# A change to a kernel

A Trainium2 kernel in Tile for eight cores. Each change is traced through the code before it is run; then its result is given, and at the end why.

## The inputs

From the reference program:

~~~python
D_MODEL = 2048
BATCH = 1
SEQ = 512
DEPTH = 1
MEM_LEN = 256
HEAD_DIM = 128
N_CONV_GROUPS = 4
CONV_W = N_CONV_GROUPS * HEAD_DIM
CONV_K = 31
N_FOX_HEADS = 8
FOX_W = N_FOX_HEADS * HEAD_DIM
N_MEM_HEADS = 4
MEM_W = N_MEM_HEADS * HEAD_DIM
MIX_W = CONV_W + FOX_W + MEM_W
Q_BLOCK = 128
EPS = 1e-6
FORGET_BIAS_INIT = 2.0
SPLITS = (
    CONV_W,
    2 * CONV_W,
    3 * CONV_W,
    3 * CONV_W + FOX_W,
    3 * CONV_W + 2 * FOX_W,
    3 * CONV_W + 3 * FOX_W,
    3 * CONV_W + 3 * FOX_W + N_FOX_HEADS,
    3 * CONV_W + 4 * FOX_W + N_FOX_HEADS,
    3 * CONV_W + 4 * FOX_W + N_FOX_HEADS + MEM_W,
)
D_IN = 3 * CONV_W + 4 * FOX_W + N_FOX_HEADS + 2 * MEM_W
kernel_name = "hybrid_conformer_fox_memory_layer"
_drawn_inputs = setup_float32
def setup_float32(seed: int = 0) -> dict:
    key = jax.random.key(0)
    ks = jax.random.split(key, 16)
    n = jax.random.normal
    f32 = jnp.float32
    return {
        "x": n(ks[0], (BATCH, SEQ, D_MODEL), f32),
        "mem": n(ks[1], (BATCH, MEM_LEN, D_MODEL), f32),
        "norm_g": 1.0 + 0.05 * n(ks[2], (DEPTH, D_MODEL), f32),
        "mem_norm_g": 1.0 + 0.05 * n(ks[3], (DEPTH, D_MODEL), f32),
        "w_in": n(ks[4], (DEPTH, D_MODEL, D_IN), f32) * D_MODEL ** -0.5,
        "b_f": FORGET_BIAS_INIT + 0.1 * n(ks[5], (DEPTH, N_FOX_HEADS), f32),
        "conv_w": n(ks[6], (DEPTH, CONV_K, CONV_W), f32) * CONV_K ** -0.5,
        "conv_b": 0.02 * n(ks[7], (DEPTH, CONV_W), f32),
        "conv_ln_g": 1.0 + 0.05 * n(ks[8], (DEPTH, CONV_W), f32),
        "conv_ln_b": 0.02 * n(ks[9], (DEPTH, CONV_W), f32),
        "w_conv_pw": n(ks[10], (DEPTH, CONV_W, CONV_W), f32) * CONV_W ** -0.5,
        "w_mem_kv": n(ks[11], (DEPTH, D_MODEL, 2 * MEM_W), f32) * D_MODEL ** -0.5,
        "w_out": n(ks[12], (DEPTH, MIX_W, D_MODEL), f32) * MIX_W ** -0.5,
        "final_g": 1.0 + 0.05 * n(ks[13], (D_MODEL,), f32),
    }
def setup_float32(seed=0):
    import zlib
    import numpy as np
    out = dict(_drawn_inputs(seed))
    spreads = {}
    factors = {'norm_g': 2.746,
     'mem_norm_g': 8.0,
     'b_f': 52.72,
     'conv_b': 7.977,
     'conv_ln_g': 5.575,
     'conv_ln_b': 36.416}
    for name, (base, spread) in spreads.items():
        noise = np.random.default_rng([zlib.crc32(name.encode()), seed]).standard_normal(out[name].shape)
        drawn = base * np.exp(spread * noise) if base else spread * noise
        out[name] = __import__('jax').numpy.asarray(drawn.astype(out[name].dtype))
    for name, factor in factors.items():
        out[name] = (out[name] * factor).astype(out[name].dtype)
    return out
def setup_inputs():
    return {k: jnp.asarray(v).astype(jnp.bfloat16) for k, v in setup_float32(0).items()}
~~~

## The kernel

This version passes the check below.

~~~python
from concourse import mybir
import concourse.bass as bass
from concourse.libnrt import PhysicalAddress, get_dma_mask_from_physical, logical_to_physical_core_id
BF = mybir.dt.bfloat16
F32 = mybir.dt.float32
I32 = mybir.dt.int32
ALU = mybir.AluOpType
ACTF = mybir.ActivationFunctionType
AX = mybir.AxisListType
ET = mybir.EngineType
EPS = 1e-6
AXES = ("core_a", "core_b", "hbm")
GROUPS = [list(range(8))]
D = 2048
NEG = -1e30
QSCALE = 128.0 ** -0.5
def input_shard_spec():
    return {
        "x": (None, None, AXES),
        "mem": (None, None, AXES),
        "norm_g": (None, AXES),
        "mem_norm_g": (None, AXES),
        "conv_w": (None, None, AXES),
        "conv_b": (None, AXES),
        "w_mem_kv": (None, None, AXES),
        "w_out": (None, None, AXES),
        "final_g": (AXES,),
    }
def kernel(tc, ins, outs):
    nc = tc.nc
    out = outs[0]
    V, A, P, T, SP = nc.vector, nc.scalar, nc.gpsimd, nc.tensor, nc.sync
    SYNC = mybir.DependencyInfo(mybir.DependencyClass.Sync, mybir.DependencyReason.DATA)
    with (
        tc.sbuf_pool(name="sb", bufs=1) as sb,
        tc.sbuf_pool(name="wk", bufs=2) as wk,
        tc.psum_pool(name="pp", bufs=2) as pp,
        tc.psum_pool(name="pm", bufs=4) as pm,
        tc.psum_pool(name="pz", bufs=1) as pz,
        tc.manual_schedule(engines={ET.PE, ET.DVE, ET.Activation}),
    ):
        def st(shape, dt, name):
            return sb.tile(shape, dt, name=name, tag=name)
        def pmt(shape, dt, name):
            return pm.tile(shape, dt, name=name, tag="pm")
        xT = [st([128, 8, 512], BF, f"xT{i}") for i in range(2)]
        s_all = st([128, 8, 6], F32, "s_all")
        memT = [st([128, 8, 256], BF, f"memT{i}") for i in range(2)]
        u_all = st([128, 4, 64], BF, "u_all")
        cg_all = st([128, 4, 64], BF, "cg_all")
        kv_all = st([128, 8, 256], BF, "kv_all")
        mq_all = st([128, 8, 64], BF, "mq_all")
        yf_all = [st([128, 8, 128], BF, f"yf_all{i}") for i in range(4)]
        yc_all = st([128, 4, 8, 64], BF, "yc_all")
        ym_all = st([128, 4, 8, 64], BF, "ym_all")
        z_all = [st([128, 8, 258], BF, f"z_all{b}") for b in range(4)]
        shared = [*xT, s_all, *memT, u_all, cg_all, kv_all, mq_all, *yf_all, yc_all, ym_all, *z_all]
        xr = st([128, 4, 256], BF, "xr")
        SP.dma_start(out=xr[:], in_=ins["x"][0, :, :].rearrange("(b p) c -> p b c", p=128))
        gg = st([128, 4], BF, "gg")
        A.dma_start(out=gg[:, 0:2], in_=ins["norm_g"][0, :].rearrange("(k p) -> p k", p=128))
        mr = st([128, 2, 256], BF, "mr")
        A.dma_start(out=mr[:], in_=ins["mem"][0, :, :].rearrange("(b p) c -> p b c", p=128))
        pid = SP.partition_id()
        w_in = ins["w_in"]
        late, late2, late3 = [], [], []
        def wslice(dst, col, n):
            return SP.dma_start(out=dst, in_=w_in[0, :, bass.ds(col, n)].rearrange("(j p) c -> p j c", p=128))
        def wt(n, name):
            return st([128, 16, n], BF, name)
        w_ab, w_q, w_k, w_v = wt(128, "w_ab"), wt(128, "w_q"), wt(128, "w_k"), wt(130, "w_v")
        w_cg, w_kv, w_mq, w_fg = wt(64, "w_cg"), wt(128, "w_kv"), wt(128, "w_mq"), wt(128, "w_fg")
        w_o = wt(256, "w_o")
        w_pw = st([128, 4, 512], BF, "w_pw")
        cw = st([16, 128], BF, "cw")
        gf = st([128, 256], BF, "gf")
        bf_t = st([128, 1], BF, "bf_t")
        cb_t = st([64, 1], BF, "cb_t")
        lng = st([128, 8], BF, "lng")
        V.memset(cw[:], 0.0)
        cwf = ins["conv_w"][:].flatten()
        wslice(w_ab[:, :, 0:64], pid * 64, 64)
        wslice(w_ab[:, :, 64:128], pid * 64 + 512, 64)
        late.append(wslice(w_q[:], pid * 128 + 1536, 128))
        late.append(wslice(w_k[:], pid * 128 + 2560, 128))
        late.append(wslice(w_v[:, :, 128:129], pid + 4608, 1))
        late.append(wslice(w_v[:, :, 0:128], pid * 128 + 3584, 128))
        late.append(SP.dma_start(out=bf_t[:], in_=ins["b_f"][0:1, bass.ds(pid, 1)].to_broadcast([128, 1])))
        late2.append(SP.dma_start(out=w_kv[:], in_=ins["w_mem_kv"][0, :, :].rearrange("(j p) c -> p j c", p=128)))
        late2.append(wslice(w_cg[:], pid * 64 + 1024, 64))
        late2.append(wslice(w_mq[:], pid * 128 + 5640, 128))
        late2.append(SP.dma_start(out=w_pw[:], in_=ins["w_conv_pw"][0, :, :].rearrange("(p c) o -> p c o", c=4)))
        late3.append(wslice(w_fg[:], pid * 128 + 4616, 128))
        late3.append(SP.dma_start(out=w_o[:, 0:4, :], in_=ins["w_out"][0, 0:512, :].rearrange("(p r) c -> p r c", r=4)))
        late3.append(SP.dma_start(out=w_o[:, 4:16, :], in_=ins["w_out"][0, 512:2048, :].rearrange("(j p) c -> p j c", p=128)))
        def after(group, ev, why):
            for i in group:
                tc.add_manual_dep(i.ins, ev.ins.name, SYNC, reason=why)
        ident = st([128, 128], BF, "ident")
        P.memset(ident[:], 0.0)
        P.affine_select(out=ident[:], in_=ident[:], pattern=[[-1, 128]], compare_op=ALU.not_equal,
                        fill=1.0, base=0, channel_multiplier=1)
        P.dma_start(out=cw[0:15, :], in_=cwf[0:1920].rearrange("(j c) -> j c", c=128))
        P.dma_start(out=cw[15:16, 0:64], in_=cwf[1920:1984].rearrange("(j c) -> j c", c=64))
        P.dma_start(out=gg[:, 2:4], in_=ins["mem_norm_g"][0, :].rearrange("(k p) -> p k", p=128))
        cmask = st([128, 128], BF, "cmask")
        P.memset(cmask[:], 0.0)
        P.affine_select(out=cmask[:], in_=cmask[:], pattern=[[-1, 128]], compare_op=ALU.is_ge,
                        fill=NEG, base=0, channel_multiplier=1)
        P.dma_start(out=cb_t[:], in_=ins["conv_b"][0, :].rearrange("(c o) -> c o", o=1))
        P.dma_start(out=lng[:, 0:4], in_=ins["conv_ln_g"][0, :].rearrange("(p c) -> p c", c=4))
        P.dma_start(out=lng[:, 4:8], in_=ins["conv_ln_b"][0, :].rearrange("(p c) -> p c", c=4))
        P.dma_start(out=gf[:], in_=ins["final_g"][:].rearrange("(o c) -> o c", o=1).to_broadcast([128, 256]))
        onesf = st([128, 128], F32, "onesf")
        V.memset(onesf[:], 1.0)
        mhalf = st([128, 6], F32, "mhalf")
        V.memset(mhalf[:], -0.5)
        warm = st([128, 1], F32, "warm")
        A.activation(warm[:], onesf[:, 0:1], ACTF.Tanh)
        U2 = st([128, 544], BF, "U2")
        V.memset(U2[:], 0.0)
        ones_m = st([128, 128], BF, "ones_m")
        V.memset(ones_m[:], 1.0)
        ones32 = st([1, 512], F32, "ones32")
        V.memset(ones32[:], 1.0)
        id32 = st([128, 128], F32, "id32")
        V.tensor_copy(id32[:], ident[:])
        e2 = st([128, 64], BF, "e2")
        V.tensor_copy(e2[0:64, :], ident[0:64, 0:64])
        V.tensor_copy(e2[64:128, :], ident[64:128, 64:128])
        gT = st([128, 4], F32, "gT")
        V.tensor_copy(gT[:, 0:2], gg[:, 0:2])
        with tc.collective(replica_groups=GROUPS, shared_outs=[t[:] for t in shared], sems=len(shared)) as cc:
            sems = list(cc.sems)
            def bcast(dst, src, **kw):
                sem = sems.pop(0)
                inc = cc.remote_dma_broadcast_einops(dst, src, remote_sem=sem, **kw)
                cc.wait_inc(sem, inc, acquire=[dst])
            ROWS = dict(rearrange="R (a b) (S f) -> S (R a) b f", sizes={"a": 16, "b": 4, "f": 64})
            ssq = st([128, 6], F32, "ssq")
            sqj = st([128, 256], BF, "sqj")
            for b in range(4):
                A.activation(sqj[:], xr[:, b, :], ACTF.Square, accum_out=ssq[:, b:b + 1])
            xg = [st([128, 4, 128], BF, f"xg{kk}") for kk in range(2)]
            for kk in range(2):
                ps_t = pmt([128, 4, 128], BF, f"ps_t{kk}")
                for b in range(4):
                    T.transpose(ps_t[:, b, :], xr[:, b, kk * 128:(kk + 1) * 128], ident[:])
                V.tensor_scalar(xg[kk][:], ps_t[:], gT[:, kk:kk + 1], None, ALU.mult)
            sqk = st([128, 256], BF, "sqk")
            for b in range(2):
                ev = V.tensor_tensor_reduce(out=sqk[:], in0=mr[:, b, :], in1=mr[:, b, :], scale=1.0, scalar=0.0,
                                            op0=ALU.mult, op1=ALU.add, accum_out=ssq[:, 4 + b:5 + b])
            for kk in range(2):
                bcast(xT[kk][:], xg[kk][:].rearrange("p b f -> p (b f)"), repeat="R p f -> S p R f")
                if kk == 0:
                    bcast(s_all[:].bitcast(I32), ssq[:].bitcast(I32), repeat="R p f -> S p R f")
            after(late, ev, "x goes first")
            ps_mt = pmt([128, 2, 256], BF, "ps_mt")
            for kk in range(2):
                for b in range(2):
                    T.transpose(ps_mt[:, kk, b * 128:(b + 1) * 128], mr[:, b, kk * 128:(kk + 1) * 128], ident[:])
            ps_wm = pmt([128, 512], F32, "ps_wm")
            for i in range(11):
                T.matmul(ps_wm[:], lhsT=ones_m[:], rhs=U2[:, 0:512], start=True, stop=True)
            ps_cw = pmt([128, 16], BF, "ps_cw")
            T.transpose(ps_cw[:], cw[:], ident[0:16, 0:16])
            V.tensor_copy(gT[:, 2:4], gg[:, 2:4])
            rc = st([128, 6], F32, "rc")
            V.reduce_sum(rc[:], s_all[:].rearrange("p r f -> p f r"), axis=AX.X)
            V.tensor_scalar(rc[:], rc[:], 1.0 / D, EPS, ALU.mult, ALU.add)
            P.tensor_tensor(out=rc[:], in0=rc[:], in1=mhalf[:], op=ALU.pow)
            dg = st([128, 6, 128], F32, "dg")
            for b in range(6):
                V.tensor_scalar(dg[:, b, :], id32[:], rc[:, b:b + 1], None, ALU.mult)
            mg = [st([128, 256], BF, f"mg{kk}") for kk in range(2)]
            for kk in range(2):
                V.tensor_scalar(mg[kk][:], ps_mt[:, kk, :], gT[:, 2 + kk:3 + kk], None, ALU.mult)
                bcast(memT[kk][:], mg[kk][:], repeat="R p f -> S p R f")
            for b in range(4):
                P.memset(z_all[b][:, 1:8, :].bitcast(I32), 0)
            cwT = st([128, 16], F32, "cwT")
            V.tensor_copy(cwT[:], ps_cw[:])
            taps = st([128, 16, 64], BF, "taps")
            V.tensor_tensor(out=taps[:], in0=e2[:].unsqueeze(1).to_broadcast([128, 16, 64]),
                            in1=cwT[:].unsqueeze(2).to_broadcast([128, 16, 64]), op=ALU.mult)
            def mm(ps, w, src, lo, hi):
                for i in range(lo, hi):
                    kk, r = i // 8, i % 8
                    T.matmul(ps, lhsT=w[:, 2 * r + kk, :], rhs=src[kk][:, r, :], start=(i == 0), stop=(i == 15))
            def proj(w, name, lo=0, hi=16, ps=None):
                if ps is None:
                    ps = pp.tile([128, 512], F32, name=name, tag="pp")
                mm(ps[:], w, xT, lo, hi)
                return ps
            ps_ab = proj(w_ab, "ps_ab", 0, 8)
            ps_R = pmt([128, 512], F32, "ps_R")
            T.matmul(ps_R[:], lhsT=onesf[:], rhs=dg[:, 0:4, :].rearrange("p b f -> p (b f)"), start=True, stop=True)
            R = st([128, 512], F32, "R")
            A.activation(R[:], ps_R[:], ACTF.Copy)
            ps_Rm = pmt([128, 256], F32, "ps_Rm")
            T.matmul(ps_Rm[:], lhsT=onesf[:], rhs=dg[:, 4:6, :].rearrange("p b f -> p (b f)"), start=True, stop=True)
            Rm = st([128, 256], F32, "Rm")
            A.activation(Rm[:], ps_Rm[:], ACTF.Copy)
            proj(w_ab, "ps_ab", 8, 16, ps_ab)
            ab = wk.tile([128, 512], F32, name="ab", tag="g")
            V.tensor_tensor(out=ab[64:128, :], in0=ps_ab[64:128, :], in1=R[64:128, :], op=ALU.mult)
            th = wk.tile([64, 512], F32, name="th", tag="t")
            A.activation(th[:], ab[64:128, :], ACTF.Tanh, scale=0.5)
            V.tensor_tensor(out=ab[0:64, :], in0=ps_ab[0:64, :], in1=R[0:64, :], op=ALU.mult)
            V.scalar_tensor_tensor(out=U2[0:64, 30:542], in0=th[:], scalar=1.0, in1=ab[0:64, :], op0=ALU.add, op1=ALU.mult)
            V.tensor_copy(U2[64:128, 29:541], U2[0:64, 30:542])
            ps = proj(w_q, "ps_q")
            qT = st([128, 512], BF, "qT")
            V.scalar_tensor_tensor(out=qT[:], in0=ps[:], scalar=QSCALE, in1=R[:], op0=ALU.mult, op1=ALU.mult)
            ps_c = pmt([128, 256], F32, "ps_c")
            for jj in range(16):
                for h in range(2):
                    T.matmul(ps_c[h * 64:(h + 1) * 64, :], lhsT=taps[:, jj, :], rhs=U2[:, 2 * jj + h * 256:2 * jj + h * 256 + 256],
                             start=(jj == 0), stop=(jj == 15))
            cb32 = st([64, 1], F32, "cb32")
            V.tensor_copy(cb32[:], cb_t[:])
            u_c = st([64, 512], BF, "u_c")
            for h in range(2):
                ev = V.tensor_scalar(u_c[:, h * 256:(h + 1) * 256], ps_c[h * 64:(h + 1) * 64, :], 0.5, cb32[:, 0:1], ALU.mult, ALU.add)
            bcast(u_all[:], u_c[:], **ROWS)
            after(late2, ev, "u goes first")
            ps = proj(w_k, "ps_k")
            kT = st([128, 512], BF, "kT")
            V.tensor_tensor(out=kT[:], in0=ps[:], in1=R[:], op=ALU.mult)
            v_sb = st([128, 4, 128], BF, "v_sb")
            fz = st([128, 4], F32, "fz")
            bf32 = st([128, 1], F32, "bf32")
            V.tensor_copy(bf32[:], bf_t[:])
            ln32 = st([128, 8], F32, "ln32")
            V.tensor_copy(ln32[:], lng[:])
            ps_v = [pz.tile([128, 2, 129], F32, name=f"ps_v{hb}", tag=f"pz{hb}") for hb in range(2)]
            def vproj(b):
                for i in range(16):
                    kk, r = i // 8, i % 8
                    T.matmul(ps_v[b // 2][:, b % 2, :], lhsT=xT[kk][:, r, b * 128:(b + 1) * 128],
                             rhs=w_v[:, 2 * r + kk, 0:129], start=(i == 0), stop=(i == 15))
            vproj(0)
            vproj(1)
            ps_m = pmt([128, 128], F32, "ps_m")
            for c in range(4):
                T.matmul(ps_m[:, 0:64], lhsT=ones_m[:], rhs=u_all[:, c, :], start=(c == 0), stop=(c == 3))
            for b in range(2):
                A.activation(v_sb[:, b, :], ps_v[0][:, b, 0:128], ACTF.Copy, scale=rc[:, b:b + 1])
            V.tensor_tensor(out=fz[:, 0:2], in0=ps_v[0][:, :, 128], in1=rc[:, 0:2], op=ALU.mult)
            ud = st([128, 4, 64], F32, "ud")
            mu = st([128, 64], F32, "mu")
            usq = st([128, 4, 64], BF, "usq")
            V.tensor_scalar(mu[:], ps_m[:, 0:64], -1.0 / 512, None, ALU.mult)
            V.tensor_tensor(out=ud[:], in0=u_all[:], in1=mu[:].unsqueeze(1).to_broadcast([128, 4, 64]), op=ALU.add)
            V.tensor_tensor(out=usq[:], in0=ud[:], in1=ud[:], op=ALU.mult)
            vproj(2)
            vproj(3)
            for c in range(4):
                T.matmul(ps_m[:, 64:128], lhsT=ones_m[:], rhs=usq[:, c, :], start=(c == 0), stop=(c == 3))
            V.tensor_tensor(out=fz[:, 2:4], in0=ps_v[1][:, :, 128], in1=rc[:, 2:4], op=ALU.mult)
            V.tensor_scalar(fz[:], fz[:], bf32[:, 0:1], None, ALU.add)
            na = st([128, 4], F32, "na")
            V.scalar_tensor_tensor(out=na[:], in0=fz[:], scalar=-1.0, in1=fz[:], op0=ALU.mult, op1=ALU.min)
            rv = st([128, 64], F32, "rv")
            V.tensor_scalar(rv[:], ps_m[:, 64:128], 1.0 / 512, EPS, ALU.mult, ALU.add)
            ee = st([128, 4], F32, "ee")
            A.activation(ee[:], na[:], ACTF.Exp)
            ln = st([128, 4], F32, "ln")
            A.activation(ln[:], ee[:], ACTF.Ln, bias=1.0)
            A.activation(rv[:], rv[:], ACTF.Ln)
            for b in range(2, 4):
                A.activation(v_sb[:, b, :], ps_v[1][:, b - 2, 0:128], ACTF.Copy, scale=rc[:, b:b + 1])
            A.activation(rv[:], rv[:], ACTF.Exp, scale=-0.5)
            lf = st([128, 4], F32, "lf")
            V.scalar_tensor_tensor(out=lf[:], in0=fz[:], scalar=0.0, in1=ln[:], op0=ALU.min, op1=ALU.subtract)
            ps_kv = pp.tile([128, 256], F32, name="ps_kv", tag="pp")
            mm(ps_kv[:], w_kv, memT, 0, 16)
            ps_f = pmt([1, 512], F32, "ps_f")
            for b in range(4):
                T.transpose(ps_f[:, b * 128:(b + 1) * 128], lf[:, b:b + 1], id32[:])
            kv = st([128, 256], BF, "kv")
            ev = V.tensor_tensor(out=kv[:], in0=ps_kv[:], in1=Rm[:], op=ALU.mult)
            bcast(kv_all[:], kv[:], repeat="R p f -> S p R f")
            after(late3, ev, "keys go first")
            crow = st([1, 512], F32, "crow")
            V.tensor_tensor_scan(out=crow[:], data0=ones32[:], data1=ps_f[:], initial=0.0, op0=ALU.mult, op1=ALU.add)
            ps_cg = pp.tile([128, 256], F32, name="ps_cg", tag="pp")
            for i in range(16):
                kk, r = i // 8, i % 8
                for h in range(2):
                    T.matmul(ps_cg[h * 64:(h + 1) * 64, :], lhsT=w_cg[:, 2 * r + kk, :], rhs=xT[kk][:, r, h * 256:(h + 1) * 256],
                             start=(i == 0), stop=(i == 15))
            cbc = st([128, 512], F32, "cbc")
            P.partition_broadcast(cbc[:], crow[:])
            cg = st([64, 512], BF, "cg")
            for h in range(2):
                V.tensor_tensor(out=cg[:, h * 256:(h + 1) * 256], in0=ps_cg[h * 64:(h + 1) * 64, :],
                                in1=R[h * 64:(h + 1) * 64, h * 256:(h + 1) * 256], op=ALU.mult)
            bcast(cg_all[:], cg[:], **ROWS)
            V.tensor_tensor(out=ud[:], in0=ud[:], in1=rv[:].unsqueeze(1).to_broadcast([128, 4, 64]), op=ALU.mult)
            V.tensor_tensor(out=ud[:], in0=ud[:], in1=ln32[:, 0:4].unsqueeze(2).to_broadcast([128, 4, 64]), op=ALU.mult)
            V.tensor_tensor(out=ud[:], in0=ud[:], in1=ln32[:, 4:8].unsqueeze(2).to_broadcast([128, 4, 64]), op=ALU.add)
            ut = st([128, 4, 64], F32, "ut")
            A.activation(ut[:], ud[:], ACTF.Tanh, scale=0.5)
            us = st([128, 4, 64], BF, "us")
            PT = st([128, 4, 512], BF, "PT")
            nm = st([128, 4], F32, "nm")
            rl = st([128, 4], F32, "rl")
            pes = [None] * 4
            def scores(qb):
                n = (qb + 1) * 128
                ps_s = pmt([128, 512], F32, f"ps_s{qb}")
                T.matmul(ps_s[:, 0:n], lhsT=qT[:, qb * 128:n], rhs=kT[:, 0:n], start=True, stop=False)
                T.matmul(ps_s[:, qb * 128:n], lhsT=ident[:], rhs=cmask[:], start=False, stop=True)
                s_sb = wk.tile([128, 512], F32, name="s_sb", tag="s_sb", bufs=4)
                V.tensor_tensor_reduce(out=s_sb[:, 0:n], in0=ps_s[:, 0:n], in1=cbc[:, 0:n], scale=1.0, scalar=-3.0e38,
                                       op0=ALU.subtract, op1=ALU.max, accum_out=nm[:, qb:qb + 1])
                V.tensor_scalar(nm[:, qb:qb + 1], nm[:, qb:qb + 1], -1.0, None, ALU.mult)
                pe = wk.tile([128, 512], BF, name="pe", tag="pe", bufs=4)
                A.activation(pe[:, 0:n], s_sb[:, 0:n], ACTF.Exp, bias=nm[:, qb:qb + 1], accum_out=rl[:, qb:qb + 1])
                pes[qb] = pe
            def normp(qb):
                n = (qb + 1) * 128
                V.reciprocal(rl[:, qb:qb + 1], rl[:, qb:qb + 1])
                V.tensor_scalar(pes[qb][:, 0:n], pes[qb][:, 0:n], rl[:, qb:qb + 1], 0.5, ALU.mult, ALU.mult)
            def probsT(qb):
                n = (qb + 1) * 128
                ps_p = pmt([128, 4, 128], BF, f"ps_p{qb}")
                for kb in range(qb + 1):
                    T.transpose(ps_p[:, kb, :], pes[qb][:, kb * 128:(kb + 1) * 128], ident[:])
                V.tensor_copy(PT[:, 0:qb + 1, qb * 128:n], ps_p[:, 0:qb + 1, :])
            def rgate(src, name):
                t = st([128, 4, 64], F32, "t" + name)
                A.activation(t[:], src, ACTF.Tanh, scale=0.5)
                s_ = st([128, 4, 64], F32, "s" + name)
                V.scalar_tensor_tensor(out=s_[:], in0=t[:], scalar=1.0, in1=src, op0=ALU.add, op1=ALU.mult)
                return s_
            ps = proj(w_mq, "ps_mq", 0, 8)
            V.scalar_tensor_tensor(out=us[:], in0=ut[:], scalar=1.0, in1=ud[:], op0=ALU.add, op1=ALU.mult)
            scores(0)
            scores(1)
            proj(w_mq, "ps_mq", 8, 16, ps)
            mq = st([128, 512], BF, "mq")
            V.tensor_tensor(out=mq[:], in0=ps[:], in1=R[:], op=ALU.mult)
            bcast(mq_all[:], mq[:], rearrange="R p (S f) -> S p R f", sizes={"f": 64})
            scores(2)
            scores(3)
            normp(0)
            normp(1)
            mv = st([128, 2, 4, 128], BF, "mv")
            ps_vt = pz.tile([128, 2, 4, 128], BF, name="ps_vt", tag="pz0")
            for mb in range(2):
                for h in range(4):
                    T.transpose(ps_vt[:, mb, h, :], kv_all[:, 4 + h, mb * 128:(mb + 1) * 128], ident[:])
            ps_w = pz.tile([128, 4, 64], F32, name="ps_w", tag="pz1")
            for co in range(4):
                for ci in range(4):
                    T.matmul(ps_w[:, co, :], lhsT=w_pw[:, ci, co::4], rhs=us[:, ci, :], start=(ci == 0), stop=(ci == 3))
            ps = proj(w_fg, "ps_fg", 0, 2)
            nm2 = st([128, 2], F32, "nm2")
            rl2 = st([128, 2], F32, "rl2")
            pe2 = st([128, 2, 256], BF, "pe2")
            PTm = st([128, 2, 2, 128], BF, "PTm")
            ps_ms = pmt([128, 2, 256], F32, "ps_ms")
            for h in range(4):
                t = h % 2
                T.matmul(ps_ms[t * 64:(t + 1) * 64, h // 2, :], lhsT=mq_all[:, h, :], rhs=kv_all[:, h, :], start=True, stop=True)
            V.reduce_max(nm2[:], ps_ms[:], axis=AX.X)
            V.tensor_scalar(nm2[:], nm2[:], -QSCALE, None, ALU.mult)
            for i in range(2):
                A.activation(pe2[:, i, :], ps_ms[:, i, :], ACTF.Exp, scale=QSCALE, bias=nm2[:, i:i + 1], accum_out=rl2[:, i:i + 1])
            normp(2)
            normp(3)
            proj(w_fg, "ps_fg", 2, 7, ps)
            probsT(0)
            probsT(1)
            V.reciprocal(rl2[:], rl2[:])
            for i in range(2):
                V.tensor_scalar(pe2[:, i, :], pe2[:, i, :], rl2[:, i:i + 1], 0.5, ALU.mult, ALU.mult)
            A.activation(mv[:], ps_vt[:], ACTF.Copy)
            proj(w_fg, "ps_fg", 7, 10, ps)
            probsT(2)
            probsT(3)
            sgc = rgate(cg_all[:], "gc")
            y_c = st([128, 4, 64], BF, "y_c")
            V.scalar_tensor_tensor(out=y_c[:], in0=ps_w[:], scalar=0.25, in1=sgc[:], op0=ALU.mult, op1=ALU.mult)
            bcast(yc_all[:], y_c[:], repeat="R p c f -> S p c R f")
            proj(w_fg, "ps_fg", 10, 13, ps)
            ps_mp = pmt([128, 2, 2, 128], BF, "ps_mp")
            for i in range(2):
                for mb in range(2):
                    T.transpose(ps_mp[:, mb, i, :], pe2[:, i, mb * 128:(mb + 1) * 128], ident[:])
            A.activation(PTm[:], ps_mp[:], ACTF.Copy)
            sgm = rgate(mq_all[:, 4:8, :], "gm")
            proj(w_fg, "ps_fg", 13, 16, ps)
            fg = wk.tile([128, 512], F32, name="fg", tag="g")
            ft = wk.tile([128, 512], F32, name="ft", tag="t")
            for h in range(2):
                sl = slice(h * 256, (h + 1) * 256)
                V.tensor_tensor(out=fg[:, sl], in0=ps[:, sl], in1=R[:, sl], op=ALU.mult)
                A.activation(ft[:, sl], fg[:, sl], ACTF.Tanh, scale=0.5)
            ps_o = pmt([128, 512], F32, "ps_o")
            y_f = st([128, 512], BF, "y_f")
            for qb in range(4):
                sl = slice(qb * 128, (qb + 1) * 128)
                for kb in range(qb + 1):
                    T.matmul(ps_o[:, sl], lhsT=v_sb[:, kb, :], rhs=PT[:, kb, sl], start=(kb == 0), stop=(kb == qb))
            ps_om = pmt([128, 4, 64], F32, "ps_om")
            for h in range(4):
                for mb in range(2):
                    T.matmul(ps_om[:, h, :], lhsT=mv[:, mb, h, :], rhs=PTm[:, mb, h // 2, (h % 2) * 64:(h % 2) * 64 + 64],
                             start=(mb == 0), stop=(mb == 1))
            y_m = st([128, 4, 64], BF, "y_m")
            ps_z = [pz.tile([128, 256], F32, name=f"ps_z{i}", tag=f"pz{i}") if i < 2 else
                    pp.tile([128, 256], F32, name=f"ps_z{i}", tag="pp") for i in range(4)]
            def zrow(b, src, base, first, last):
                for c in range(4):
                    T.matmul(ps_z[b][:], lhsT=src[:, c, 2 * b:2 * b + 2, :].rearrange("p r f -> p (r f)"),
                             rhs=w_o[:, base + c, :], start=(first and c == 0), stop=(last and c == 3))
            def zres(b):
                T.matmul(ps_z[b][:], lhsT=ident[:], rhs=xr[:, b, :], start=True, stop=False)
            zres(0)
            zrow(0, yc_all, 0, False, False)
            zres(1)
            zrow(1, yc_all, 0, False, False)
            zres(2)
            zrow(2, yc_all, 0, False, False)
            for h in range(2):
                sl = slice(h * 256, (h + 1) * 256)
                V.tensor_tensor(out=fg[:, sl], in0=fg[:, sl], in1=ps_o[:, sl], op=ALU.mult)
                if h == 0:
                    V.tensor_tensor(out=y_m[:], in0=ps_om[:], in1=sgm[:], op=ALU.mult)
                    bcast(ym_all[:], y_m[:], repeat="R p c f -> S p c R f")
            for qb in range(4):
                sl = slice(qb * 128, (qb + 1) * 128)
                V.scalar_tensor_tensor(out=y_f[:, sl], in0=ft[:, sl], scalar=1.0, in1=fg[:, sl], op0=ALU.add, op1=ALU.mult)
                bcast(yf_all[qb][:], y_f[:, sl], repeat="R p f -> S p R f")
            A.activation(warm[:], onesf[:, 0:1], ACTF.Sqrt)
            zres(3)
            zrow(3, yc_all, 0, False, False)
            def zfox(b):
                for r in range(8):
                    T.matmul(ps_z[b][:], lhsT=yf_all[b][:, r, :], rhs=w_o[:, 4 + r, :], start=False, stop=(r == 7))
            def zout(b):
                zj = wk.tile([128, 256], BF, name="zj", tag="zj")
                A.activation(zj[:], ps_z[b][:], ACTF.Square, accum_out=z_all[b][:, 0, 256:258].bitcast(F32))
                V.tensor_tensor(out=z_all[b][:, 0, 0:256], in0=ps_z[b][:], in1=gf[:], op=ALU.mult)
            zsem = [sems.pop(0) for _ in range(4)]
            epst = st([128, 1], F32, "epst")
            V.memset(epst[:], EPS)
            def block(b):
                zrow(b, ym_all, 12, False, False)
                zfox(b)
                zout(b)
                for arm in tc.SwitchCoreId([ET.Pool], n=256):
                    rank = arm.logical % 8
                    base = arm.logical - rank
                    phys = [logical_to_physical_core_id(base + r, arm.node_id_4 & 1, trn_type="TRN2") for r in range(8)]
                    masks = [get_dma_mask_from_physical(p, phys[0]) for p in phys]
                    to = PhysicalAddress.from_phys(phys[0])
                    if rank == 0:
                        cc.wait_inc(zsem[b], sum(m.bit_count() for m in masks[1:]), acquire=[z_all[b][:]])
                    else:
                        cc.remote_dma(z_all[b][:, rank, :].bitcast(I32), z_all[b][:, 0, :].bitcast(I32), remote_sem=zsem[b],
                                      pid=to.pnc, routing_id=to.rid, dma_engine_mask=masks[rank])
            obs, sds = [], []
            def scale(b):
                s1 = wk.tile([128, 1], F32, name="s1", tag="s1", bufs=4)
                V.reduce_sum(s1[:], z_all[b][:, :, 256:258].bitcast(F32).rearrange("p r o -> p (r o)"), axis=AX.X)
                A.activation(s1[:], s1[:], ACTF.Sqrt, scale=1.0 / D, bias=epst[:])
                sds.append(s1)
            def final(b):
                V.reciprocal(sds[b][:], sds[b][:])
                ob = wk.tile([128, 8, 256], BF, name="ob", tag="ob", bufs=4)
                V.tensor_scalar(ob[:], z_all[b][:, :, 0:256], sds[b][:, 0:1], None, ALU.mult)
                obs.append(ob)
            block(0)
            block(1)
            scale(0)
            final(0)
            block(2)
            scale(1)
            final(1)
            block(3)
            scale(2)
            final(2)
            scale(3)
            final(3)
            with tc.If(pid == 0):
                for b in range(4):
                    SP.dma_start(out=out[0, b * 128:(b + 1) * 128, :], in_=obs[b][:].rearrange("p r c -> p (r c)"))
~~~

## The check

Each version is built for the chip and then run in the instruction-level simulator with its race detector on. The run must end, and the outputs must be finite and agree with the reference within bounds. A version can fail by a data race, a semaphore race, a deadlock, NaN or inf, wrong values, a read of memory that it has not written, or a refusal by the build. The simulator fills memory that was never written with NaN and refuses most reads of bytes that still belong to an earlier tile. Tile gives a tile its slot at its first write; tiles of one tag take their slots in the order in which the code first writes them, while other ready work may be reordered; a deadlock over slots is found when the kernel is built. The race detector takes semaphore waits and drains, with what follows from them, as order. Queue order serves between TensorE's matmuls and transposes, except in the row-tile case below; on another engine it does not order a compute instruction's write after an earlier compute instruction's read, whatever the distance. It also counts as data races, when nothing orders them, two engines on one PSUM bank and 32-partition quadrant, reads included; two matmuls from different row tiles of one tiling mode into one bank and quadrant; and two Pool instructions in which different Q7 cores both read or both write the same 16 partitions, the cores being counted from each operand's start partition. A wait on an engine's compute instruction covers its earlier compute instructions. Most reads of SBUF or PSUM bytes last written under another tensor's name are refused, padding included.

## Change 1, to the kernel above

~~~diff
--- before.py
+++ after.py
@@ -63,7 +63,7 @@
         A.dma_start(out=mr[:], in_=ins["mem"][0, :, :].rearrange("(b p) c -> p b c", p=128))
         pid = SP.partition_id()
         w_in = ins["w_in"]
-        late, late2, late3 = [], [], []
+        late, late2, late3, late4 = [], [], [], []
         def wslice(dst, col, n):
             return SP.dma_start(out=dst, in_=w_in[0, :, bass.ds(col, n)].rearrange("(j p) c -> p j c", p=128))
         def wt(n, name):
@@ -82,17 +82,22 @@
         wslice(w_ab[:, :, 0:64], pid * 64, 64)
         wslice(w_ab[:, :, 64:128], pid * 64 + 512, 64)
         late.append(wslice(w_q[:], pid * 128 + 1536, 128))
+        late.append(SP.dma_start(out=gg[:, 2:4], in_=ins["mem_norm_g"][0, :].rearrange("(k p) -> p k", p=128)))
         late.append(wslice(w_k[:], pid * 128 + 2560, 128))
+        late.append(SP.dma_start(out=cb_t[:], in_=ins["conv_b"][0, :].rearrange("(c o) -> c o", o=1)))
         late.append(wslice(w_v[:, :, 128:129], pid + 4608, 1))
         late.append(wslice(w_v[:, :, 0:128], pid * 128 + 3584, 128))
         late.append(SP.dma_start(out=bf_t[:], in_=ins["b_f"][0:1, bass.ds(pid, 1)].to_broadcast([128, 1])))
+        late.append(SP.dma_start(out=lng[:, 0:4], in_=ins["conv_ln_g"][0, :].rearrange("(p c) -> p c", c=4)))
+        late.append(SP.dma_start(out=lng[:, 4:8], in_=ins["conv_ln_b"][0, :].rearrange("(p c) -> p c", c=4)))
         late2.append(SP.dma_start(out=w_kv[:], in_=ins["w_mem_kv"][0, :, :].rearrange("(j p) c -> p j c", p=128)))
         late2.append(wslice(w_cg[:], pid * 64 + 1024, 64))
         late2.append(wslice(w_mq[:], pid * 128 + 5640, 128))
         late2.append(SP.dma_start(out=w_pw[:], in_=ins["w_conv_pw"][0, :, :].rearrange("(p c) o -> p c o", c=4)))
         late3.append(wslice(w_fg[:], pid * 128 + 4616, 128))
-        late3.append(SP.dma_start(out=w_o[:, 0:4, :], in_=ins["w_out"][0, 0:512, :].rearrange("(p r) c -> p r c", r=4)))
-        late3.append(SP.dma_start(out=w_o[:, 4:16, :], in_=ins["w_out"][0, 512:2048, :].rearrange("(j p) c -> p j c", p=128)))
+        late4.append(SP.dma_start(out=w_o[:, 0:4, :], in_=ins["w_out"][0, 0:512, :].rearrange("(p r) c -> p r c", r=4)))
+        late4.append(SP.dma_start(out=w_o[:, 4:16, :], in_=ins["w_out"][0, 512:2048, :].rearrange("(j p) c -> p j c", p=128)))
+        late4.append(SP.dma_start(out=gf[:], in_=ins["final_g"][:].rearrange("(o c) -> o c", o=1).to_broadcast([128, 256])))
         def after(group, ev, why):
             for i in group:
                 tc.add_manual_dep(i.ins, ev.ins.name, SYNC, reason=why)
@@ -102,15 +107,10 @@
                         fill=1.0, base=0, channel_multiplier=1)
         P.dma_start(out=cw[0:15, :], in_=cwf[0:1920].rearrange("(j c) -> j c", c=128))
         P.dma_start(out=cw[15:16, 0:64], in_=cwf[1920:1984].rearrange("(j c) -> j c", c=64))
-        P.dma_start(out=gg[:, 2:4], in_=ins["mem_norm_g"][0, :].rearrange("(k p) -> p k", p=128))
         cmask = st([128, 128], BF, "cmask")
         P.memset(cmask[:], 0.0)
         P.affine_select(out=cmask[:], in_=cmask[:], pattern=[[-1, 128]], compare_op=ALU.is_ge,
                         fill=NEG, base=0, channel_multiplier=1)
-        P.dma_start(out=cb_t[:], in_=ins["conv_b"][0, :].rearrange("(c o) -> c o", o=1))
-        P.dma_start(out=lng[:, 0:4], in_=ins["conv_ln_g"][0, :].rearrange("(p c) -> p c", c=4))
-        P.dma_start(out=lng[:, 4:8], in_=ins["conv_ln_b"][0, :].rearrange("(p c) -> p c", c=4))
-        P.dma_start(out=gf[:], in_=ins["final_g"][:].rearrange("(o c) -> o c", o=1).to_broadcast([128, 256]))
         onesf = st([128, 128], F32, "onesf")
         V.memset(onesf[:], 1.0)
         mhalf = st([128, 6], F32, "mhalf")
@@ -130,7 +130,7 @@
         V.tensor_copy(e2[64:128, :], ident[64:128, 64:128])
         gT = st([128, 4], F32, "gT")
         V.tensor_copy(gT[:, 0:2], gg[:, 0:2])
-        with tc.collective(replica_groups=GROUPS, shared_outs=[t[:] for t in shared], sems=len(shared)) as cc:
+        with tc.collective(replica_groups=GROUPS, shared_outs=[t[:] for t in shared], sems=len(shared) + 4) as cc:
             sems = list(cc.sems)
             def bcast(dst, src, **kw):
                 sem = sems.pop(0)
@@ -184,6 +184,8 @@
             taps = st([128, 16, 64], BF, "taps")
             V.tensor_tensor(out=taps[:], in0=e2[:].unsqueeze(1).to_broadcast([128, 16, 64]),
                             in1=cwT[:].unsqueeze(2).to_broadcast([128, 16, 64]), op=ALU.mult)
+            cbc = st([128, 512], F32, "cbc")
+            P.partition_broadcast(cbc[:, 0:8], ones32[0:1, 0:8])
             def mm(ps, w, src, lo, hi):
                 for i in range(lo, hi):
                     kk, r = i // 8, i % 8
@@ -276,34 +278,37 @@
             V.scalar_tensor_tensor(out=lf[:], in0=fz[:], scalar=0.0, in1=ln[:], op0=ALU.min, op1=ALU.subtract)
             ps_kv = pp.tile([128, 256], F32, name="ps_kv", tag="pp")
             mm(ps_kv[:], w_kv, memT, 0, 16)
-            ps_f = pmt([1, 512], F32, "ps_f")
-            for b in range(4):
-                T.transpose(ps_f[:, b * 128:(b + 1) * 128], lf[:, b:b + 1], id32[:])
             kv = st([128, 256], BF, "kv")
             ev = V.tensor_tensor(out=kv[:], in0=ps_kv[:], in1=Rm[:], op=ALU.mult)
             bcast(kv_all[:], kv[:], repeat="R p f -> S p R f")
             after(late3, ev, "keys go first")
+            ps_cg = pp.tile([128, 256], F32, name="ps_cg", tag="pp")
+            def cgmm(lo, hi):
+                for i in range(lo, hi):
+                    kk, r = i // 8, i % 8
+                    for h in range(2):
+                        T.matmul(ps_cg[h * 64:(h + 1) * 64, :], lhsT=w_cg[:, 2 * r + kk, :], rhs=xT[kk][:, r, h * 256:(h + 1) * 256],
+                                 start=(i == 0), stop=(i == 15))
+            cgmm(0, 5)
+            ps_f = pmt([1, 512], F32, "ps_f")
+            for b in range(4):
+                T.transpose(ps_f[:, b * 128:(b + 1) * 128], lf[:, b:b + 1], id32[:])
+            cgmm(5, 16)
             crow = st([1, 512], F32, "crow")
             V.tensor_tensor_scan(out=crow[:], data0=ones32[:], data1=ps_f[:], initial=0.0, op0=ALU.mult, op1=ALU.add)
-            ps_cg = pp.tile([128, 256], F32, name="ps_cg", tag="pp")
-            for i in range(16):
-                kk, r = i // 8, i % 8
-                for h in range(2):
-                    T.matmul(ps_cg[h * 64:(h + 1) * 64, :], lhsT=w_cg[:, 2 * r + kk, :], rhs=xT[kk][:, r, h * 256:(h + 1) * 256],
-                             start=(i == 0), stop=(i == 15))
-            cbc = st([128, 512], F32, "cbc")
             P.partition_broadcast(cbc[:], crow[:])
-            cg = st([64, 512], BF, "cg")
-            for h in range(2):
-                V.tensor_tensor(out=cg[:, h * 256:(h + 1) * 256], in0=ps_cg[h * 64:(h + 1) * 64, :],
-                                in1=R[h * 64:(h + 1) * 64, h * 256:(h + 1) * 256], op=ALU.mult)
-            bcast(cg_all[:], cg[:], **ROWS)
             V.tensor_tensor(out=ud[:], in0=ud[:], in1=rv[:].unsqueeze(1).to_broadcast([128, 4, 64]), op=ALU.mult)
             V.tensor_tensor(out=ud[:], in0=ud[:], in1=ln32[:, 0:4].unsqueeze(2).to_broadcast([128, 4, 64]), op=ALU.mult)
             V.tensor_tensor(out=ud[:], in0=ud[:], in1=ln32[:, 4:8].unsqueeze(2).to_broadcast([128, 4, 64]), op=ALU.add)
             ut = st([128, 4, 64], F32, "ut")
             A.activation(ut[:], ud[:], ACTF.Tanh, scale=0.5)
             us = st([128, 4, 64], BF, "us")
+            cg = st([64, 512], BF, "cg")
+            for h in range(2):
+                V.tensor_tensor(out=cg[:, h * 256:(h + 1) * 256], in0=ps_cg[h * 64:(h + 1) * 64, :],
+                                in1=R[h * 64:(h + 1) * 64, h * 256:(h + 1) * 256], op=ALU.mult)
+            V.scalar_tensor_tensor(out=us[:], in0=ut[:], scalar=1.0, in1=ud[:], op0=ALU.add, op1=ALU.mult)
+            bcast(cg_all[:], cg[:], **ROWS)
             PT = st([128, 4, 512], BF, "PT")
             nm = st([128, 4], F32, "nm")
             rl = st([128, 4], F32, "rl")
@@ -337,12 +342,20 @@
                 V.scalar_tensor_tensor(out=s_[:], in0=t[:], scalar=1.0, in1=src, op0=ALU.add, op1=ALU.mult)
                 return s_
             ps = proj(w_mq, "ps_mq", 0, 8)
-            V.scalar_tensor_tensor(out=us[:], in0=ut[:], scalar=1.0, in1=ud[:], op0=ALU.add, op1=ALU.mult)
+            ps_w = pz.tile([128, 4, 64], F32, name="ps_w", tag="pz1")
+            for co in range(4):
+                for ci in range(4):
+                    T.matmul(ps_w[:, co, :], lhsT=w_pw[:, ci, co::4], rhs=us[:, ci, :], start=(ci == 0), stop=(ci == 3))
             scores(0)
             scores(1)
+            sgc = rgate(cg_all[:], "gc")
+            y_c = st([128, 4, 64], BF, "y_c")
+            V.scalar_tensor_tensor(out=y_c[:], in0=ps_w[:], scalar=0.25, in1=sgc[:], op0=ALU.mult, op1=ALU.mult)
+            bcast(yc_all[:], y_c[:], repeat="R p c f -> S p c R f")
             proj(w_mq, "ps_mq", 8, 16, ps)
             mq = st([128, 512], BF, "mq")
-            V.tensor_tensor(out=mq[:], in0=ps[:], in1=R[:], op=ALU.mult)
+            ev = V.tensor_tensor(out=mq[:], in0=ps[:], in1=R[:], op=ALU.mult)
+            after(late4, ev, "queries go first")
             bcast(mq_all[:], mq[:], rearrange="R p (S f) -> S p R f", sizes={"f": 64})
             scores(2)
             scores(3)
@@ -353,10 +366,6 @@
             for mb in range(2):
                 for h in range(4):
                     T.transpose(ps_vt[:, mb, h, :], kv_all[:, 4 + h, mb * 128:(mb + 1) * 128], ident[:])
-            ps_w = pz.tile([128, 4, 64], F32, name="ps_w", tag="pz1")
-            for co in range(4):
-                for ci in range(4):
-                    T.matmul(ps_w[:, co, :], lhsT=w_pw[:, ci, co::4], rhs=us[:, ci, :], start=(ci == 0), stop=(ci == 3))
             ps = proj(w_fg, "ps_fg", 0, 2)
             nm2 = st([128, 2], F32, "nm2")
             rl2 = st([128, 2], F32, "rl2")
@@ -378,21 +387,17 @@
             V.reciprocal(rl2[:], rl2[:])
             for i in range(2):
                 V.tensor_scalar(pe2[:, i, :], pe2[:, i, :], rl2[:, i:i + 1], 0.5, ALU.mult, ALU.mult)
+            sgm = rgate(mq_all[:, 4:8, :], "gm")
             A.activation(mv[:], ps_vt[:], ACTF.Copy)
             proj(w_fg, "ps_fg", 7, 10, ps)
             probsT(2)
             probsT(3)
-            sgc = rgate(cg_all[:], "gc")
-            y_c = st([128, 4, 64], BF, "y_c")
-            V.scalar_tensor_tensor(out=y_c[:], in0=ps_w[:], scalar=0.25, in1=sgc[:], op0=ALU.mult, op1=ALU.mult)
-            bcast(yc_all[:], y_c[:], repeat="R p c f -> S p c R f")
             proj(w_fg, "ps_fg", 10, 13, ps)
             ps_mp = pmt([128, 2, 2, 128], BF, "ps_mp")
             for i in range(2):
                 for mb in range(2):
                     T.transpose(ps_mp[:, mb, i, :], pe2[:, i, mb * 128:(mb + 1) * 128], ident[:])
             A.activation(PTm[:], ps_mp[:], ACTF.Copy)
-            sgm = rgate(mq_all[:, 4:8, :], "gm")
             proj(w_fg, "ps_fg", 13, 16, ps)
             fg = wk.tile([128, 512], F32, name="fg", tag="g")
             ft = wk.tile([128, 512], F32, name="ft", tag="t")
@@ -426,12 +431,11 @@
             zrow(1, yc_all, 0, False, False)
             zres(2)
             zrow(2, yc_all, 0, False, False)
+            V.tensor_tensor(out=y_m[:], in0=ps_om[:], in1=sgm[:], op=ALU.mult)
+            bcast(ym_all[:], y_m[:], repeat="R p c f -> S p c R f")
             for h in range(2):
                 sl = slice(h * 256, (h + 1) * 256)
                 V.tensor_tensor(out=fg[:, sl], in0=fg[:, sl], in1=ps_o[:, sl], op=ALU.mult)
-                if h == 0:
-                    V.tensor_tensor(out=y_m[:], in0=ps_om[:], in1=sgm[:], op=ALU.mult)
-                    bcast(ym_all[:], y_m[:], repeat="R p c f -> S p c R f")
             for qb in range(4):
                 sl = slice(qb * 128, (qb + 1) * 128)
                 V.scalar_tensor_tensor(out=y_f[:, sl], in0=ft[:, sl], scalar=1.0, in1=fg[:, sl], op0=ALU.add, op1=ALU.mult)
@@ -447,6 +451,7 @@
                 A.activation(zj[:], ps_z[b][:], ACTF.Square, accum_out=z_all[b][:, 0, 256:258].bitcast(F32))
                 V.tensor_tensor(out=z_all[b][:, 0, 0:256], in0=ps_z[b][:], in1=gf[:], op=ALU.mult)
             zsem = [sems.pop(0) for _ in range(4)]
+            zloc = [sems.pop(0) for _ in range(4)]
             epst = st([128, 1], F32, "epst")
             V.memset(epst[:], EPS)
             def block(b):
@@ -463,7 +468,7 @@
                         cc.wait_inc(zsem[b], sum(m.bit_count() for m in masks[1:]), acquire=[z_all[b][:]])
                     else:
                         cc.remote_dma(z_all[b][:, rank, :].bitcast(I32), z_all[b][:, 0, :].bitcast(I32), remote_sem=zsem[b],
-                                      pid=to.pnc, routing_id=to.rid, dma_engine_mask=masks[rank])
+                                      pid=to.pnc, routing_id=to.rid, dma_engine_mask=masks[rank], local_sem=zloc[b])
             obs, sds = [], []
             def scale(b):
                 s1 = wk.tile([128, 1], F32, name="s1", tag="s1", bufs=4)
@@ -477,12 +482,12 @@
                 obs.append(ob)
             block(0)
             block(1)
+            block(2)
             scale(0)
             final(0)
-            block(2)
+            block(3)
             scale(1)
             final(1)
-            block(3)
             scale(2)
             final(2)
             scale(3)
~~~

### Trace

1. Hunks in order.
   - A `late4` list is added.
   - The DMAs of `gg[:, 2:4]`, `cb_t` and `lng` move from Pool to SP and into `late`. `gf` moves to SP and into `late4`, joined by both `w_o` loads, which leave `late3`.
   - The collective takes `len(shared) + 4` semaphores.
   - `cbc` is allocated earlier, with a small `P.partition_broadcast(cbc[:, 0:8], ones32[0:1, 0:8])`.
   - `ps_cg` matmuls are split 0–5 and 5–16 around the `ps_f` transposes (tags pp, pm).
   - On DVE, `cg` moves behind the three `ud` steps, and `us` follows it.
   - `ps_w` (tag pz1), `sgc`, `y_c` and the `yc_all` broadcast move up around `scores`. `after(late4, ev, ...)` hangs on `mq`.
   - `sgm` moves ahead of the `mv` copy, and `y_m` with its broadcast moves ahead of the `fg` loop.
   - `zloc` takes four semaphores, passed as `local_sem`.
   - `block(2)` runs before `scale(0)`, and `block(3)` before `scale(1)`.

2. Late loads. `late` waits for the second `V.tensor_tensor_reduce(... accum_out=ssq[:, 4 + b:5 + b])`. Could a reader of a late buffer sit ahead of that event on DVE?
   - `V.tensor_copy(gT[:, 2:4], gg[:, 2:4])` comes after it, and so do `cb32` and `ln32`.
   - `V.tensor_copy(gT[:, 0:2], gg[:, 0:2])` does come before it, in the same tile. It needs only bytes 0–3 of each partition, and the late DMA writes bytes 4–7.
   - If dependencies were held per whole tile, this copy would wait on a DMA that waits on a later DVE instruction, which is a cycle.
   - The bytes are disjoint, and a tracker of access overlap draws no edge. The printed lines do not show the tracker's grain. This stays a small residue, not a finding.

3. `late4`. The event is the `mq` multiply.
   - First use of `w_o` is `zrow(0, yc_all, 0, ...)` on PE, long after `mq`'s matmuls. First use of `gf` is in `zout(0)` on DVE, after `mq`.
   - `mq` depends on `w_mq` (`late2`), `xT` and `R`, none of them in `late4`.
   - `late3` now holds `w_fg`, first read in `proj(w_fg, "ps_fg", 0, 2)`, after `kv`. No cycle.
   - As operands, these are plain uncast copies, legal on the SP path. `gf` repeats its source, which the Trainium skill's DMA page allows; only the destination must name each element once.

4. Semaphore count. `shared` holds 2+1+2+4+4+2+4 = 19. Broadcasts pop xT0, s_all, xT1, memT0, memT1, u, kv, cg, yc, mq, ym and yf0–3, which is 15. `zsem` pops 4 and `zloc` 4, total 23 = 19+4. The order of yc and mq is swapped, but identically on every core, so both ends of each transfer still use the same semaphore.

5. Warm `partition_broadcast`.
   - `ones32` is written whole by `V.memset(ones32[:], 1.0)` before it, so the eight elements read are real.
   - The second call overwrites all of `cbc`, so the write-after-write on Pool is a tracked dependency. Both calls start at partition 0 for input and output, so each partition belongs to the same core in both.
   - Readers of `cbc` are only in `scores`, after the full write. The ones left in columns 0–7 never survive.

6. `ps_cg` and `ps_f`. Slots of pp by first write: ps_ab, ps_q, ps_k, ps_kv, ps_cg, ps_mq, ps_fg, ps_z2, ps_z3 over two banks.
   - `ps_cg` takes ps_k's bank, free after `kT`. `ps_mq` takes ps_kv's, free after `kv`. `ps_fg` takes ps_cg's, free after `cg`, which precedes `scores(0)` on DVE. The order equals the old one.
   - `cgmm(0, 5)` runs i = 0..4 with start at i = 0. i = 4 is kk 0, r 4. `cgmm(5, 16)` crosses to kk 1 at i = 8 and stops at 15.
   - The transposes between write another pm bank, so the open groups' written bits are untouched. The two halves h sit on different quadrants of the ps_cg bank, with full-height K, so they are column tiles only.
   - `ps_f` needs `lf`, issued on DVE before `kv`, and `crow` comes after `kv`. PE does not wait on anything DVE does later.

7. DVE order in the middle: lf, kv, crow, ud ×3, cg ×2, us. `us` needs `ut` on ScalarE, whose input `ud` is finished earlier; ScalarE's preceding work is the v_sb copies and `rv`. `cg` needs PE through i = 15. PE then does mq 0–8, and `ps_w` waits for `us`. Everything points backwards.

8. `ps_w` in pz1. Is ps_v1 finished there? Its readers are `V.tensor_tensor(out=fz[:, 2:4], ...)` and the ScalarE copies for b = 2, 3. All precede `ut` in their engines' orders, so the slot is free. `w_pw` is in `late2`, released by `u_c`. `y_c` is the sole reader of `ps_w`, and `ps_z1` reuses the bank later.

9. The early `sgc`. ScalarE order: exp 0, exp 1, tanh on `cg_all`, exp 2, exp 3.
   - That tanh waits for `cg` from all eight cores. Could a core need `sgc` before it sends `cg`?
   - `cg` is made on DVE before `us`, and its broadcast needs only `cg`. No core's send waits on a receive of the same tensor.
   - The `mq` multiply follows `y_c` on DVE, so `mq_all` comes after `cg_all` everywhere, a consistent order.
   - The open ps_mq group crosses `ps_w` and `scores`, which use other banks.

10. `sgm` and `y_m`. `mq_all` has already been acquired for the `ps_ms` matmuls, and `sgm` lies after `pe2`'s exps on ScalarE. `mv` follows, and PE uses it only in `ps_om`. `y_m` reads `ps_om`, issued on PE before `zres(0)`. It needs nothing from the `fg` loop.

11. `local_sem=zloc[b]`. Each is its own semaphore with one increment source per core, and no printed line waits on it, so no wait can be met by the wrong increment. The DMA's source `z_all[b][:, 0, :]` is never rewritten after `zout(b)`; `scale` and `final` only read it. How the collective's end treats an unwaited local increment is not printed.

12. Tail order.
    - ScalarE and DVE now do zout 0, 1, 2, then scale 0. On rank 0 scale 0 waits for `zsem[0]`; the other ranks send without waiting on rank 0's `z`.
    - Pool still meets the arms in the order 0, 1, 2, 3 of their data.
    - `zj` has two slots, so its third write waits only on ScalarE's own first use. `s1` and `ob` have four slots for four tiles. `sds` and `obs` are still appended in order 0..3.
    - On ranks other than 0, rows 1–7 are zeros from the Pool memset, and the row-0 squares keep the sum positive.

13. Weighing. No certain fault was found. The riskiest new access is the late DMA into `gg[:, 2:4]`, next to the early read of `gg[:, 0:2]`; `V.tensor_copy(gT[:, 2:4], gg[:, 2:4])`, behind the event on DVE, orders the bytes that matter. Remaining doubts are that tracker's grain (a deadlock) and the unwaited `zloc` increments (a semaphore race). The forecast is a pass.

Verdict before the run: it passes the check (chance of passing: 80 in 100).

### Result

The version failed with a semaphore race.

~~~text
concourse.bass_interp.WorkerRaceCondition: Worker process crashed during simulation: 2 (exit code 1), 3 (exit code 1), 4 (exit code 1), 5 (exit code 1), 6 (exit code 1), 7 (exit code 1), 8 (exit code 1)
Worker 2 raised bass_rust.SemaphoreRace: Pool (I-4479) clears semaphore 120:collective_19_88 from 16 to 0 but is not ordered after these increments of it, which may then land after it:
Pool (I-829) (incremented it to 16)
(The other workers' errors are in this exception's `raised`, and on stderr.)
~~~

## Trying a fix

Worker 2's Pool instruction I-4479 clears semaphore 120, `collective_19_88`, and nothing orders the clear after I-829, which raised it to 16. Fifteen broadcasts and four `zsem` pops take slots 0 to 14 and 15 to 18; if the name carries the slot, 19 is `zloc[0]`. The change passes it as `local_sem` in the non-zero ranks' arms, but no `cc.wait_inc` announces it. On a collective's semaphore the end waits only for announced counts, so the clear may overtake the increment. Workers 2 to 8 are likely the seven sending ranks. A repair can announce the count or drop the semaphore. Nothing rewrites row 0 after the send, and the sends passed without `local_sem`, so dropping it from all four blocks suffices; the four slots then have no use.

~~~diff
--- before.py
+++ after.py
@@ -131,5 +131,5 @@
         gT = st([128, 4], F32, "gT")
         V.tensor_copy(gT[:, 0:2], gg[:, 0:2])
-        with tc.collective(replica_groups=GROUPS, shared_outs=[t[:] for t in shared], sems=len(shared) + 4) as cc:
+        with tc.collective(replica_groups=GROUPS, shared_outs=[t[:] for t in shared], sems=len(shared)) as cc:
             sems = list(cc.sems)
             def bcast(dst, src, **kw):
@@ -452,5 +452,4 @@
                 V.tensor_tensor(out=z_all[b][:, 0, 0:256], in0=ps_z[b][:], in1=gf[:], op=ALU.mult)
             zsem = [sems.pop(0) for _ in range(4)]
-            zloc = [sems.pop(0) for _ in range(4)]
             epst = st([128, 1], F32, "epst")
             V.memset(epst[:], EPS)
@@ -469,5 +468,5 @@
                     else:
                         cc.remote_dma(z_all[b][:, rank, :].bitcast(I32), z_all[b][:, 0, :].bitcast(I32), remote_sem=zsem[b],
-                                      pid=to.pnc, routing_id=to.rid, dma_engine_mask=masks[rank], local_sem=zloc[b])
+                                      pid=to.pnc, routing_id=to.rid, dma_engine_mask=masks[rank])
             obs, sds = [], []
             def scale(b):
~~~

The sends return to the form that passed, and the 19 slots match 15 broadcasts plus four `zsem` entries, so no unannounced local increment is left to race with the clear. The new loads, the earlier `ps_w`, `sgc` and `y_m`, and the later `scale` calls stay. The message came at the clear of a collective semaphore, so most of the order has likely run; rank 0's path and the output values remain the doubt. Chance of passing: 91 in 100.

The patched version passed the check.

The run confirms that without `local_sem` the end of the kernel raises no race; the patched version was not run on a chip. The patch cures the fault by removing the increments that no line announced. It gives up the separate local count of each send, which no printed line used, and keeps the rest of the change. No other printed place passes `local_sem`.

## Why change 1 failed

The rule, from the message: a clear must be ordered after every earlier increment of the semaphore it clears. It is settled that the kernel's end waits for every announced count, and only `cc.wait_inc` announces one here. Before the change, these sends named no local semaphore of the collective, so no such increment existed.

Whether a chip is harmed is not shown by the code or the message.

The trace in hindsight. Step 11 went wrong. It saw that `zloc[b]` has one increment source and that "no printed line waits on it", and concluded that no wait could be met by the wrong increment. That tests only one form of a semaphore race; the message shows another, a clear that is not ordered after an increment. The step then set the matter aside as the collective's unprinted end, and step 13 named it as a doubt but forecast a pass. The printed code had the contrast: every broadcast is paired with `cc.wait_inc(sem, inc, acquire=[dst])` and each `zsem[b]` with a `cc.wait_inc` on rank 0, while `zloc` alone has an increment and no `wait_inc`.

The other doubt of step 13, a deadlock over the two halves of `gg`, did not come about: the patched version keeps those loads and passed.

To carry over. When a change adds an increment of a collective's semaphore, as a new `local_sem` does, look on every core whose semaphore gains it for the `cc.wait_inc` that announces the count, or for other order between the increment and the clear; without either, the increment may land after the clear.
